# A change to a kernel

A Trainium2 kernel in Tile. Each change is traced through the code before it is run; then its result is given, and at the end why.

## The inputs

From the reference program:

~~~python
D_MODEL = 1024
BATCH = 1
SEQ = 256
DEPTH = 2
GRID_W = 64
CTX_LEN = 256
F32 = jnp.float32
N_EVEN = (DEPTH + 1) // 2
N_ODD = DEPTH // 2
A_HEADS = 4
A_DK = 128
A_DV = 128
A_WIDTH = A_HEADS * A_DK
A_CHUNK = 64
A_IN = 5 * A_WIDTH
B_HEADS = 8
B_KV_HEADS = 2
B_HEAD_DIM = 64
B_QW = B_HEADS * B_HEAD_DIM
B_KVW = B_KV_HEADS * B_HEAD_DIM
B_IN = B_QW + 2 * B_KVW
B_WINDOW = 128
B_BLOCK = 128
ROPE_BASE = 10000.0
EVEN_IN = A_IN + B_IN
EVEN_OUT = A_HEADS * A_DV + B_QW
C_GROUP = 16
C_GROUPS = 32
C_WIDTH = C_GROUP * C_GROUPS
C_STATE = 64
R_HEADS = 8
R_HEAD = 64
R_WIDTH = R_HEADS * R_HEAD
R_LORA_W = 64
R_LORA_A = 64
R_LORA_G = 128
R_SPLITS = (R_WIDTH, R_WIDTH, R_WIDTH, R_LORA_W, R_LORA_W, R_LORA_A, R_LORA_A, R_LORA_G)
R_IN = sum(R_SPLITS)
ODD_IN = C_WIDTH + R_IN
ODD_OUT = C_WIDTH + R_WIDTH
D_FF = 2816
N_EXPERTS = 8
TOP_K = 2
E_FF = 2816
DEEPNORM_ALPHA = (2 * DEPTH) ** 0.25
DEEPNORM_BETA = (8 * DEPTH) ** -0.25
LN_EPS = 1e-5
RWKV_GN_EPS = 64e-5
~~~

The reference program's inputs, by name, type and shape:

~~~text
x: float32 [1, 256, 1024]
c: float32 [1, 1024]
ctx: float32 [1, 256, 1024]
c_ctx: float32 [1024]
ada_w: float32 [2, 1024, 6144]
ada_b: float32 [2, 6144]
ln_g: float32 [2, 2, 1024]
ln_b: float32 [2, 2, 1024]
ev_w_in: float32 [1, 1024, 3328]
ev_w_out: float32 [1, 1024, 1024]
hg_lb: float32 [1, 512]
hg_norm_g: float32 [1, 512]
attn_sink: float32 [1, 8]
ffn_w_gate: float32 [1, 1024, 2816]
ffn_w_up: float32 [1, 1024, 2816]
ffn_w_down: float32 [1, 2816, 1024]
od_w_in: float32 [1, 1024, 2432]
od_w_out: float32 [1, 1024, 1024]
s5_lam_re: float32 [1, 2, 32, 64]
s5_lam_im: float32 [1, 2, 32, 64]
s5_log_dt: float32 [1, 2, 32]
s5_b_re: float32 [1, 32, 64, 16]
s5_b_im: float32 [1, 32, 64, 16]
s5_c_re: float32 [1, 32, 16, 64]
s5_c_im: float32 [1, 32, 16, 64]
s5_d: float32 [1, 512]
s5_glu_w: float32 [1, 512, 512]
rwkv_mu: float32 [1, 1920]
rwkv_w0: float32 [1, 2, 512]
rwkv_w2: float32 [1, 2, 64, 512]
rwkv_a0: float32 [1, 2, 512]
rwkv_a2: float32 [1, 2, 64, 512]
rwkv_g2: float32 [1, 128, 512]
rwkv_k_k: float32 [1, 512]
rwkv_k_a: float32 [1, 512]
rwkv_r_k: float32 [1, 8, 64]
rwkv_ln_g: float32 [1, 512]
rwkv_ln_b: float32 [1, 512]
moe_router_w: float32 [1, 1024, 8]
moe_router_b: float32 [1, 8]
moe_w_gate: float32 [1, 8, 1024, 2816]
moe_w_up: float32 [1, 8, 1024, 2816]
moe_w_down: float32 [1, 8, 2816, 1024]
~~~

## The kernel

This version passes the check below. Parts that the changes do not touch are left out, as marked.

~~~python
from contextlib import ExitStack
import numpy as np
import concourse.bass as bass
import concourse.tile as tile
from concourse import mybir
F32 = mybir.dt.float32
F32R = mybir.dt.float32r
I32 = mybir.dt.int32
U32 = mybir.dt.uint32
AF = mybir.ActivationFunctionType
OP = mybir.AluOpType
AX = mybir.AxisListType
PSUM = bass.MemoryType.PSUM
D = 1024
KB = 8
T = 512
FF = 2816
FB = 22
NE = 8
MRAW = 8
# ... lines 21 to 26 stand in the diff
    return np.ascontiguousarray(w.reshape(kk // 128, 128, n // 128, 128).transpose(2, 1, 0, 3))
def _pairs(w):
    kk, n = w.shape
    return np.ascontiguousarray(w.reshape(kk // 256, 2, 128, 2, n // 2).transpose(3, 0, 2, 1, 4))
def _cols(v):
    return np.ascontiguousarray(v.reshape(-1, 128).T)
def layout(inp):
    a = {}
    f = {k: np.asarray(v) for k, v in inp.items()}
    a["xc"] = np.concatenate([f["ctx"][0], f["x"][0]], 0).reshape(4, 128, D).transpose(1, 0, 2)
    a["cond"] = np.stack([f["c_ctx"].reshape(KB, 128).T, f["c"][0].reshape(KB, 128).T], -1)
    aw = f["ada_w"].reshape(2, KB, 128, 12, 512)
    a["ada_w"] = aw.transpose(0, 3, 2, 1, 4)
# ... lines 40 to 77 left out
    units = []
# ... lines 79 to 99 left out
def constants():
# ... lines 101 to 118 left out
    inv = (np.float32(10000.0) ** (-np.arange(16, dtype=np.float32) / np.float32(16))).astype(np.float32)
    ang = np.concatenate([(pos // 64).astype(np.float32)[:, None] * inv,
                          (pos % 64).astype(np.float32)[:, None] * inv], -1)
# ... lines 122 to 141 left out
class Build:
    def __init__(self, tc, a, stop=None, dumps=None):
# ... lines 144 to 146 left out
        self.lo_turn, self.lo_every, self.busy = 0, 2, 0
    def dump(self, name, ap):
        if self.dumps is not None and name in self.a:
# ... lines 150 to 152 left out
    def tr(self, out, in_):
        p = in_.shape[0]
        self.nc.tensor.transpose(out, in_, self.ident[:p, :p])
# ... lines 156 to 161 left out
    def split(self, pool, raw, shape, tag, bufs=None):
# ... lines 163 to 165 left out
        self.lo_turn = (self.lo_turn + 1) % self.lo_every
# ... lines 167 to 172 left out
    def rstd(self, pool, var, n, eps, op=OP.add):
# ... lines 174 to 179 left out
        for _ in range(3):
# ... lines 181 to 185 left out
        raw = self.wraw.tile([128, kb, 128] if kb else [128, 2, 512], F32, name="wraw", tag="wraw")
# ... lines 187 to 191 left out
    def gemm(self, out, raw, xh, xl, order=None):
# ... lines 193 to 195 left out
        for n, k in enumerate(order):
# ... lines 197 to 200 left out
    def rows(self, out, raws, act, tiles, first=True, last=True):
        for j, (n, raw) in enumerate(raws):
# ... lines 203 to 209 left out
    def gate_rows(self, pool, m, c, streams=(0, 1), bank=None):
        g = pool.tile([128, len(streams), D], F32, name="gb", tag="gb", bufs=1)
        for i, s in enumerate(streams):
            for h in range(2):
                pt = (bank or self.psum_tp)()
                for k in range(4):
                    col = m[:, c + h * 4 + k, s:s + 1]
                    self.tr(pt[:, k * 128:k * 128 + 128], col.to_broadcast([128, 128]))
                self.nc.scalar.copy(g[:, i, h * 512:h * 512 + 512], pt)
        return g
    def add_rows(self, pool, t, h, p, g, alpha=None, bufs=2):
# ... lines 221 to 224 left out
        if alpha is None:
# ... lines 226 to 228 left out
    PHASES = dict(mixers=dict(mm="A", tp="B", mx="C", ax="D"), dense=dict(mm="DADAD", tp="C", mx="C", ax="B"),
                  keys=dict(mm="DADAD", mx="CBC"), units=dict(mm="D", tp="C", mx="ABA"), tail=dict(mm="CCDD", tp="ABA", mx="ABA", ax="D"))
# ... lines 231 to 243 left out
    def psum_ax(self, name=None):
        return self.bank("ax", name)
    def run(self):
        tc, nc, a = self.tc, self.nc, self.a
        with ExitStack() as es:
            self.es = es
            self.per = es.enter_context(tc.tile_pool(name="per", bufs=1))
# ... lines 251 to 256 left out
            if self.stop == 'rwkv':
                self.open_x()
                self.phase("dense")
                with tc.tile_pool(name="adap", bufs=1) as self.adap:
                    self.ada_bufs = 2
                    for _ in self.early():
                        pass
                    e1, m = ExitStack(), self.mod[1]
                    pool = tc.tile_pool(name="hp1", bufs=1)
                self.hp = e1.enter_context(pool)
                with tc.tile_pool(name="hraw", bufs=1) as hr:
# ... lines 268 to 282 left out
    def setup(self):
# ... lines 284 to 290 left out
        self.scol = per.tile([128, KB, 2], F32, name="scol")
        nc.scalar.activation(self.scol, self.cond, AF.Silu)
        self.sc32 = per.tile([128, KB, 32], F32, name="sc32")
        nc.gpsimd.memset(self.sc32, 0.0)
        nc.vector.tensor_copy(self.sc32[:, :, 0:2], self.scol)
        self.sel = per.tile([128, 2], F32, name="sel")
        nc.gpsimd.dma_start(self.sel, a["c_sel"])
        self.adab = per.tile([128, 2, 48], F32, name="adab")
        nc.gpsimd.dma_start(self.adab, a["ada_b"].rearrange("l p n -> p l n"))
# ... lines 300 to 306 left out
        self.mod = [per.tile([128, 48, 2], F32, name=f"mod{l}") for l in range(2)]
    def ada(self, l, chunks):
        nc, a = self.nc, self.a
        for n in chunks:
            p = self.psum_ax()
            for s in range(4):
                raw = self.adap.tile([128, 2, 512], F32, name="adaw", tag="adaw", bufs=self.ada_bufs)
                nc.sync.dma_start(raw, a["ada_w"][l, n, :, s * 2:s * 2 + 2])
                for k in range(2):
                    kk = s * 2 + k
                    g = kk % 4 * 32
                    self.mm(p[g:g + 32], self.sc32[:, kk], raw[:, k], s < 2, s >= 2)
                if s < 3:
                    yield
            row = self.adap.tile([128, 512], F32, name="adar", tag="adar", bufs=1)
            self.evac(row, p)
            yield
            q = self.psum_ax()
            for b in range(4):
                self.mm(q[:, b * 2:b * 2 + 2], row[:, b * 128:b * 128 + 128], self.sel, True, True)
            m = self.mod[l][:, n * 4:n * 4 + 4]
            qv = q[:, 0:8].rearrange("p (b s) -> p b s", s=2)
# ... lines 329 to 334 stand in the diff
    def make_h(self, hs, rawp, tiles, scale, bias, streams=(0, 1), raws=None, bank=None):
        nc = self.nc
        V = nc.vector
        lo_, hi_ = streams[0] * 256, streams[-1] * 256 + 256
        nt = hi_ - lo_
        for k in range(KB):
            p = (bank or self.psum_tp)()
            for t in range(nt // 128):
                tt = lo_ // 128 + t
                self.tr(p[:, t * 128:t * 128 + 128], tiles[tt // 2][:, tt % 2, k * 128:k * 128 + 128])
            raw = rawp.tile([128, nt], F32, name="hraw", tag="hraw", bufs=512 // nt * 2 if raws is None else KB)
            for i, s in enumerate(streams):
                r, q = (x[:, i * 256:i * 256 + 256] for x in (raw, p))
                if k % 2:
                    nc.scalar.activation(r, q, AF.Identity, scale=scale(k, s), bias=bias(k, s))
                else:
                    V.tensor_scalar(r, q, scale(k, s), bias(k, s), op0=OP.mult, op1=OP.add)
            if raws is not None:
# ... lines 353 to 361 left out
    def layer0(self):
        tc, nc, a = self.tc, self.nc, self.a
        m = self.mod[0]
# ... lines 365 to 367 left out
        self.adap = e1.enter_context(tc.tile_pool(name="adap", bufs=1))
        self.ada_bufs = 10
# ... lines 370 to 373 left out
        for _ in self.ada(0, [2, 3, 0, 1]):
            pass
        hs = self.make_h(self.new_h(), xp, x0, lambda k, s: m[:, 8 + k, s:s + 1], lambda k, s: m[:, k, s:s + 1], bank=self.psum_ax)
        e1.close()
        yes = ExitStack()
        yp = yes.enter_context(tc.tile_pool(name="yp", bufs=1))
        self.yT = [tuple(yp.tile([128, 512], F32R, name=f"y{n}{b}") for n in "hl") for b in range(KB)]
        self.adap = e2.enter_context(tc.tile_pool(name="adap", bufs=1, side="right"))
        self.ada_bufs = 2
        mp = e2.enter_context(tc.tile_pool(name="mp", bufs=4, side="right"))
# ... lines 384 to 390 left out
        next(attn)
        fill = self.ada(0, [4, 5, 6, 7, 8, 9, 10, 11])
# ... lines 393 to 396 left out
        def ahead():
            for _ in attn:
                pass
            out.extend([self.psum_mm(), self.psum_mm(), self.psum_ax(), self.psum_ax()])
            for n in (0, 2, 3):
                self.rows(out, [w_out(0, n)], act, range(4), n == 0, False)
        for h in range(4):
            for _ in self.gla_head(mp, h, block, ahead if h == 3 else None):
                turn += 1
                if turn % 2 == 0:
                    next(attn, None)
                else:
                    next(fill, None)
                next(fill, None)
        for _ in fill:
# ... lines 412 to 415 left out
        lp = e2.enter_context(tc.tile_pool(name="lnp", bufs=1, side="right"))
# ... lines 417 to 421 left out
        self.adap = e2.enter_context(tc.tile_pool(name="adap", bufs=1, side="right"))
        self.ada_bufs = 2
        self.wsp.append(e2.enter_context(tc.tile_pool(name="wsq", bufs=2, side="right")))
        fill = self.early()
        hs, norm, tail = self.norm(lp, 0, 0, m, 24)
        def second(raws, act, g, alpha):
            out = [self.psum_mm() for _ in range(4)]
# ... lines 429 to 462 left out
        self.lo_every = 1000
        parts = [(0, 4), (4, 10), (10, 16), (16, 22)]
        for n, (f0, f1) in enumerate(parts):
            for f in range(f0, f1):
                if f >= 2:
                    mid(f, *up(f, slice(0, 512))[0])
                next(tail, None)
                next(fill, None)
                next(fill, None)
            if n == 0:
                for _ in tail:
                    pass
                g = self.gate_rows(lp, m, 40)
                self.lo_every = 2
            if n == 3:
                hs, norm, tail = self.norm(lp, 0, 1, self.mod[1], 0)
            for h in range(2):
# ... lines 480 to 483 left out
                out = [self.psum_mm() for _ in range(4)]
                for j in pairs:
                    self.rows(out, [w_down(h, j)], act.get, range(4), j == f0 // 2, j == f1 // 2 - 1)
                    next(fill, None)
                    next(fill, None)
                for t in range(4):
                    self.add_rows(lp, t, h, out[t], g[:, t // 2], None if n else ALPHA)
            if n == 2:
                for _ in fill:
                    pass
        for _ in tail((2, 3)):
# ... lines 495 to 502 left out
    def to_y(self, b, raw, cols=slice(None)):
# ... lines 504 to 536 left out
    def gla_head(self, mp, h, block, ahead=None):
# ... lines 538 to 542 left out
        nc.scalar.activation(q, pq, AF.Tanh, scale=0.5)
# ... lines 544 to 600 left out
        S = [{}, {}]
# ... lines 602 to 616 left out
        yield
        p = block(16 + h)
        gs = t2("gg", 1)
        nc.scalar.activation(gs, p, AF.Tanh, scale=0.5)
        V.scalar_tensor_tensor(gs, gs, 1.0, p, op0=OP.add, op1=OP.mult)
        po = self.psum_mx()
        for c in range(4):
            cs = slice(c * 128, c * 128 + 128)
            todo = [(att[:, cs], v[:, c])]
            todo += [(qp[d][:, cs], S[d][c]) for d in range(2) if c in S[d]]
            for n, (l, r) in enumerate(todo):
                self.mm(po[:, cs], l, r, n == 0, n == len(todo) - 1)
# ... lines 629 to 633 left out
        for c in range(4):
            cs = slice(c * 128, c * 128 + 128)
            nc.scalar.activation(sq[:, cs], o[:, cs], AF.Square, scale=2.0 ** -8, accum_out=ss[:, c:c + 1])
# ... lines 637 to 646 left out
        yield
    def attention(self, mp, block):
# ... lines 649 to 651 left out
        for j in (4, 0, 1, 2, 3):
# ... lines 653 to 655 left out
            pr = self.psum_ax()
# ... lines 657 to 662 left out
            if j == 4:
# ... lines 664 to 667 left out
                for c in range(4):
                    self.tr(pt[:, c * 128:c * 128 + 128], vT[:, c * 128:c * 128 + 128])
# ... lines 670 to 672 left out
        yield
        h2 = lambda g: slice(g * 64, g * 64 + 64)
        for qt in range(4):
# ... lines 676 to 678 left out
            for j in range(4):
                ps = [self.psum_ax() for _ in range(2)]
# ... lines 681 to 686 left out
                st = mp.tile([128, 4, 2], F32, name="ast", tag="ast", bufs=3)
                es = []
                for g in range(2):
                    V.tensor_reduce(st[:, 0, g:g + 1], ps[g][:, :nk * 128], axis=AX.X, op=OP.max, negate=True)
                    V.scalar_tensor_tensor(st[:, 1, g:g + 1], st[:, 0, g:g + 1], 0.125, self.nsink[:, g * 4 + j:g * 4 + j + 1],
                                           op0=OP.mult, op1=OP.min)
                    e = mp.tile([128, 512], F32, name="ae", tag="ae", bufs=3)
                    nc.scalar.activation(e[:, :nk * 128], ps[g][:, :nk * 128], AF.Exp, bias=st[:, 1, g:g + 1], scale=0.125,
                                         accum_out=st[:, 2, g:g + 1])
                    es.append(e)
                V.tensor_add(st[:, 3], self.sink[:, j::4], st[:, 1])
                nc.scalar.activation(st[:, 3], st[:, 3], AF.Exp)
                V.tensor_add(st[:, 2], st[:, 2], st[:, 3])
                V.reciprocal(st[:, 2], st[:, 2])
                dg = mp.tile([128, 2, 128], F32, name="adg", tag="adg", bufs=2)
                V.tensor_mul(dg, self.ident[:, None, :].to_broadcast([128, 2, 128]), st[:, 2, :, None].to_broadcast([128, 2, 128]))
                ets = []
                for g in range(2):
                    pt = self.psum_ax()
# ... lines 706 to 710 left out
                po = self.psum_ax()
# ... lines 712 to 715 left out
                yield
    def residual(self, rp, p, b, gate, streams=(0, 1), alpha=ALPHA):
        nc = self.nc
        z = rp.tile([128, 512], F32, name="z", tag="z", bufs=bufs)
        lo, hi = streams[0] * 2, streams[-1] * 2 + 2
        for s in streams:
            nc.scalar.activation(z[:, s * 256:s * 256 + 256], p[:, s * 256:s * 256 + 256], AF.Copy, scale=gate(s))
        pt = self.psum_tp()
        for t in range(lo, hi):
            self.tr(pt[:, t * 128:t * 128 + 128], z[:, t * 128:t * 128 + 128])
        for s in streams:
# ... lines 727 to 729 left out
    def norm(self, lp, l, i, m, c0, raws=None, rawp=None, factor=None):
# ... lines 731 to 739 left out
        hs = self.new_h() if raws is None else None
        def norm(s):
            xt = [self.x[s][:, t] for t in range(2)]
            st = lp.tile([128, 2, 2, 6], F32, name="bst", tag="bst", bufs=2)
            mv = lp.tile([128, 2, 2], F32, name="mv", tag="mv", bufs=2)
            for c in range(2):
                for t in range(2):
                    V.bn_stats(st[:, t, c], xt[t][:, c * 512:c * 512 + 512])
            for t in range(2):
                V.bn_aggr(mv[:, t], st[:, t])
# ... lines 750 to 753 left out
            nc.scalar.activation(xt[0], xt[0], AF.Identity, bias=nb[:, 0:1], scale=rs[:, 0:1])
            self.make_h(hs, rawp or lp, self.x, lambda k, s: sc[:, 0, k, s:s + 1], lambda k, s: sc[:, 1, k, s:s + 1], (s,), raws)
        def tail(tiles=range(4)):
# ... lines 757 to 759 left out
            if factor is not None:
                nc.gpsimd.tensor_scalar(gb, gb, factor, None, op0=OP.mult)
            for c in (0, 512):
                for t in tiles:
# ... lines 764 to 766 left out
                    yield
        return hs, norm, tail
    def layer1(self, hs, e1):
        tc, nc, a = self.tc, self.nc, self.a
        m = self.mod[1]
        self.phase("keys")
        yes = ExitStack()
        yp = yes.enter_context(tc.tile_pool(name="yp1", bufs=1, side="right"))
        eA = ExitStack()
        rA = eA.enter_context(tc.tile_pool(name="rA", bufs=1, side="right"))
        self.s_y, self.r_y = (tuple(yp.tile([128, 4, 256], F32R, name=f"{b}y{n}", tag=f"y{n}", bufs=2) for n in "hl") for b in "sr")
        e5 = ExitStack()
        rB = e5.enter_context(tc.tile_pool(name="rB", bufs=1, side="right"))
# ... lines 780 to 785 left out
        def u_block(q):
            p = block(q)
            u = rV.tile([128, 8, 64], F32, name="uT", tag="uT", bufs=2)
            nc.scalar.copy(u, p.rearrange("p (c j) -> p j c", j=8))
            du = self.dram.tile([128, 8, 64], F32, name=f"du{q}")
            nc.sync.dma_start(du, u)
            self.d_u.append(du)
        prep = self.rwkv_in(e1, rA, rB, block)
        self.lo_every = 2
        for n in (14, 0, 1, 12, 13):
            prep(n)
        self.lo_every = 1
        e6 = ExitStack()
        self.rwkv_prep(rA, e6.enter_context(tc.tile_pool(name="rC", bufs=1, side="right")), prep)
        e6.close()
        e7 = ExitStack()
        ra = e7.enter_context(tc.tile_pool(name="ruA", bufs=1, side="right"))
        rV = e1.enter_context(tc.tile_pool(name="rV", bufs=1))
        e6 = ExitStack()
        self.rwkv_inverse(e6)
        e6.close()
        for i in range(1, 4):
            prep(8 + i)
        self.lo_every = 2
        prep(2), prep(3)
        self.rwkv_values(rV)
# ... lines 812 to 821 stand in the diff
        self.phase("units")
        e6 = ExitStack()
        ru = e6.enter_context(tc.tile_pool(name="ru", bufs=1, side="right"))
        rL = e6.enter_context(tc.tile_pool(name="rL", bufs=1, side="right"))
        em = ExitStack()
# ... lines 827 to 841 stand in the diff
                for h in range(2):
                    nc.sync.dma_start(self.wo[:, h], a["od_w_out"][h, 0])
            if n == 7:
                self.rwkv_finish(ru, yp, 0)
            next(s5, None), next(s5, None)
        for _ in s5:
            pass
        e3.close()
        if self.stop == "rwkv":
            self.rwkv_finish(ru, yp, 1)
            for b, y in (("s", self.s_y), ("r", self.r_y)):
                for q in (0, 3):
                    o = ru.tile([128, 256], F32, name="dbg", tag="dbg", bufs=1)
# ... lines 855 to 860 left out
        self.lnp = em.enter_context(tc.tile_pool(name="lnp1", bufs=1))
        mp = em.enter_context(tc.tile_pool(name="moe", bufs=1))
# ... lines 863 to 866 left out
        next(out)
        self.rwkv_finish(ru, yp, 1)
        for e in (e6, e7, e5, eA):
            e.close()
        self.yp = yp
        self.mraw = em.enter_context(tc.tile_pool(name="mraw", bufs=1, side="right"))
# ... lines 873 to 875 left out
        kp = em.enter_context(tc.tile_pool(name="mk", bufs=1, side="right"))
# ... lines 877 to 887 left out
    def out_proj(self, op, m):
# ... lines 889 to 892 left out
        for t, pieces in enumerate(self.TILES):
# ... lines 894 to 896 left out
        out = [[self.psum_mm() for _ in range(2)] for _ in range(2)]
# ... lines 898 to 916 left out
        yield
        ws = {(n, h): weights(n, h) for h in range(2) for n in (2, 3)}
        for h in range(2):
            for t in range(2):
                for n in (2, 3):
                    product(n, h, t, ws[n, h])
                self.add_rows(op, 2 + t, h, out[t][h], g[:, 0], ALPHA, 1)
        yield
    def early(self):
# ... lines 926 to 932 stand in the diff
                yield
        for _ in ops:
            yield
        es.close()
    def cmul(self, pool, outr, outi, ar, ai, br, bi, shape, tag, eng=None):
        e = eng or self.nc.vector
        n = int(np.prod(shape[1:]))
        def tmp(i):
            t = pool.tile([shape[0], n], F32, name=f"{tag}{i}", tag=f"{tag}{i}", bufs=1)
# ... lines 942 to 950 left out
        if outr is None:
# ... lines 952 to 954 left out
    def s5_params(self, sp):
        nc, a = self.nc, self.a
        V = nc.vector
        one = lambda n, shape: sp.tile(shape, F32, name=n, bufs=1)
# ... lines 959 to 974 left out
        ki = sp.tile([128, 32], I32, name="s5k", bufs=1)
# ... lines 976 to 1039 left out
        for n in (1, 2, 4):
            b = lambda ri: pw[:, ri, :, n:n + 1].to_broadcast([128, 32, n])
            self.cmul(sp, pw[:, 0, :, n + 1:2 * n + 1], pw[:, 1, :, n + 1:2 * n + 1], pw[:, 0, :, 1:n + 1], pw[:, 1, :, 1:n + 1],
                      b(0), b(1), [128, 32, n], f"pw{n}_")
# ... lines 1044 to 1046 left out
        for i in range(3):
            self.cmul(sp, u[:, 0], u[:, 1], u[:, 0], u[:, 1], u[:, 0], u[:, 1], [128, 32], "us_")
        up = one("s5up", [128, 6, 2, 32])
        for i in range(6):
            V.tensor_copy(up[:, i], u)
            if i < 5:
                self.cmul(sp, u[:, 0], u[:, 1], u[:, 0], u[:, 1], u[:, 0], u[:, 1], [128, 32], "us_")
# ... lines 1054 to 1072 left out
        self.cmul(sp, Bb[:, 0], Bb[:, 1], cv(0), cv(1), bv(0), bv(1), [128, 16, 2, 16], "bb_")
# ... lines 1074 to 1081 left out
    def s5_ops(self, sp):
        nc, a = self.nc, self.a
        V = nc.vector
        C, dcol, pw, up, Bb, Bst, rh = self.s5_params(sp)
        yield
# ... lines 1087 to 1089 left out
        for e in range(8):
            to, half = self.s5_dram[e // 2], e % 2
            ps = slice(e * 2, e * 2 + 2)
            E = sp.tile([128, 3, 4, 64], F32, name="s5E", bufs=1)
            V.memset(E[:, 0, :, 0:1], 1.0)
            V.memset(E[:, 1, :, 0:1], 0.0)
            for i in range(6):
                n = 1 << i
                b = lambda ri: up[:, i, ri, e * 4:e * 4 + 4, None].to_broadcast([128, 4, n])
                self.cmul(sp, E[:, 0, :, n:2 * n], E[:, 1, :, n:2 * n], E[:, 0, :, 0:n], E[:, 1, :, 0:n], b(0), b(1),
# ... lines 1100 to 1103 left out
            yield
            ca = sp.tile([128, 2, 2, 2, 9, 16], F32, name="ca", bufs=1)
            wb = sp.tile([128, 2, 2, 2, 128], F32, name="wb", bufs=1)
            for d in range(2):
# ... lines 1108 to 1110 left out
                t1, t2, t3, t4 = self.cmul(sp, None, None, cv(0), cv(1), pv(0), pv(1), [128, 2, 9, 16], "bb_")
# ... lines 1112 to 1117 left out
                ba = sp.tile([128, 2, 2, 16, 8], F32, name="ba", bufs=1)
                bo = lambda ri: ba[:, ri].rearrange("p a h j -> p a j h")
                self.cmul(sp, bo(0), bo(1), bv(0), bv(1), pj(0), pj(1), [128, 2, 8, 16], "bb_")
                yield
# ... lines 1122 to 1143 left out
    def s5(self, sp, yp):
# ... lines 1145 to 1148 left out
        for e in range(8):
# ... lines 1150 to 1193 left out
            todo = []
# ... lines 1195 to 1248 left out
    def rwkv_in(self, e1, rA, rB, block):
        nc, a, tc = self.nc, self.a, self.tc
        V = nc.vector
        rp = e1.enter_context(tc.tile_pool(name="rin", bufs=1))
# ... lines 1253 to 1270 left out
        def prep(n):
            lat = n < 4 or n == 14
            out = self.r_r[:, n] if n < 4 else self.r_k[:, n - 4] if n < 8 else self.r_v[:, n - 8] if n < 12 else (tw, ta, tg)[n - 12]
            p = block(4 + n, lat)
            self.turn ^= 1
            xp = xps[self.turn]
            ss = slice(1, 2) if lat else slice(0, 2)
            nt = 256 if lat else 512
            nc.scalar.copy(xp[:, ss, 1:257], p[:, 512 - nt:].rearrange("p (s t) -> p s t", t=256))
            t = rp.tile([128, 2, 256], F32, name="rsh", tag="rsh", bufs=2)
            o = out.rearrange("p (s t) -> p s t", t=256)
            if n not in (2, 3):
                V.tensor_add(t[:, ss], xp[:, ss, 0:256], xp[:, ss, 2:258])
                nc.scalar.activation(o, xp[:, ss, 1:257], AF.Copy, scale=mu[:, 1, n:n + 1])
                V.scalar_tensor_tensor(o, t[:, ss], mu[:, 2, n:n + 1], o, op0=OP.mult, op1=OP.add)
            else:
                nc.gpsimd.tensor_add(t[:, ss], xp[:, ss, 0:256], xp[:, ss, 2:258])
                nc.scalar.activation(t[:, ss], t[:, ss], AF.Copy, scale=mu[:, 2, n:n + 1])
                nc.scalar.activation(o, xp[:, ss, 1:257], AF.Copy, scale=mu[:, 1, n:n + 1])
                nc.gpsimd.tensor_add(o, o, t[:, ss])
            if n == 12:
                nc.scalar.activation(tw, tw, AF.Tanh)
            if n == 14:
                nc.scalar.activation(tg, tg, AF.Tanh, scale=0.5)
                V.tensor_scalar(tg, tg, 0.5, 0.5, op0=OP.mult, op1=OP.add)
        return prep
    def rwkv_prep(self, rA, rp, prep):
# ... lines 1298 to 1375 left out
        def products(i, kk, parts):
            for d, (aa, ex, en) in enumerate(parts):
                X = rp.tile([128, 8, 4, 64], F32, name="rX", tag="rX", bufs=2)
# ... lines 1379 to 1382 left out
                V.scalar_tensor_tensor(X[:, :, 2, 1:], kko[:, :, 1:], -0.5, ch(ex)[:, :, :63], op0=OP.mult, op1=OP.mult)
                V.tensor_scalar(X[:, :, 2, 0:1], kko[:, :, 0:1], -0.5, None, op0=OP.mult)
                pg = self.psum_mx().rearrange("p (c t) -> p c t", t=64)
                for c in range(8):
                    for h in range(2):
                        hr = slice(h * 64, h * 64 + 64)
                        self.mm(pg[hr, c], X[hr, c, 0], X[hr, c, 2], True, True)
# ... lines 1390 to 1392 left out
                nc.scalar.activation(aa, aa, AF.Identity, scale=ka[:, 0, i:i + 1], bias=ka[:, 1, i:i + 1])
                nc.gpsimd.tensor_mul(ch(aa), ch(aa), od(k[:, i], d))
                nc.gpsimd.tensor_mul(X[:, :, 1], ch(aa), ch(en))
                nc.scalar.copy(X[:, 4:, 3], od(ex, d)[:, 4:])
                V.tensor_copy(self.r_last[:, d, :, i:i + 1], ch(ex)[:, :, 63:64])
                dx = self.d_x[d][:, :, i].rearrange("c p x -> p c x")
                nc.sync.dma_start(dx[:, :4, :192], X[:, :4, :3].rearrange("p c s t -> p c (s t)"))
                nc.sync.dma_start(dx[:, 4:], X[:, 4:].rearrange("p c s t -> p c (s t)"))
        prep(4)
        parts = [decays(0)]
        prep(5)
        kk = [keys(0)]
        for i in range(4):
            if i < 3:
                parts.append(decays(i + 1))
                if i == 2:
                    self.lo_every = 1000
                prep(6 + i)
                kk.append(keys(i + 1))
            products(i, kk[i], parts[i])
    def rwkv_values(self, rB):
        nc = self.nc
        v = self.r_v
        self.d_v = [self.dram.tile([T, 512], F32, name=f"drv{d}") for d in range(2)]
        ch = lambda ap: ap.rearrange("p i (c t) -> p i c t", t=64)
        for t in range(4):
            rev = rB.tile([128, 4, 128], F32, name="rvr", tag="rvr", bufs=2)
            vt = v[:, :, t * 128:t * 128 + 128]
            nc.scalar.copy(ch(rev), ch(vt)[:, :, :, ::-1])
            for d, x in enumerate((vt, rev)):
                pt = self.psum_mx()
                for i in range(4):
                    self.tr(pt[:, i * 128:i * 128 + 128], x[:, i])
                o = rB.tile([128, 512], F32, name="rvo", tag="rvo", bufs=2)
                nc.scalar.copy(o, pt)
                nc.sync.dma_start(self.d_v[d][t * 128:t * 128 + 128], o)
    TILES = [[(slice(0, 128), 64, 192)], [(slice(0, 64), 0, 64), (slice(64, 128), 192, 256)]]
    PLACE = {5: (0, slice(0, 64)), 6: (0, slice(64, 128)), 4: (1, slice(0, 64)), 7: (1, slice(64, 128))}
    def rwkv_gates(self, rV, rB):
        nc, a = self.nc, self.a
        V = nc.vector
        k, r, g2, col, bd = self.r_k, self.r_r, self.r_g2, self.rcol, self.bd
        fc = rB.tile([128, 2, 2, 512], F32, name="rfc", tag="rv", bufs=1)
        self.r_f, self.r_c = fc[:, 0], fc[:, 1]
        ln = [rB.tile([128, 512], F32, name=f"rln{n}", tag=f"rt{n}", bufs=1) for n in range(2)]
        for n in range(2):
            nc.gpsimd.dma_start(ln[n], a["rw_ln"][:, n * 512:n * 512 + 512].to_broadcast([128, 512]))
        for i in range(4):
            V.scalar_tensor_tensor(k[:, i, 256:], r[:, i], col[:, 2, i:i + 1], k[:, i, 256:], op0=OP.mult, op1=OP.mult)
        for n, pieces in enumerate(self.TILES):
            pg, pb = self.psum_mm(), self.psum_mx()
            f, c = self.r_f[:, n], self.r_c[:, n]
            for rows, t0, t1 in pieces:
                nc.sync.dma_start(c[rows], self.d_v[0][256 + t0:256 + t1])
                self.mm(pg[rows], self.r_tg[:, t0:t1], g2, True, True)
                for i in range(4):
                    self.mm(pb[rows, i * 2:i * 2 + 2], k[:, i, 256 + t0:256 + t1], bd[:, ::64], True, True)
            b = rV.tile([128, 8], F32, name="rbt", tag="rbt", bufs=2)
            nc.scalar.copy(f, pg)
            nc.scalar.copy(b, pb[:, :8])
            hv = lambda x: x.rearrange("p (h v) -> p h v", v=64)
            V.tensor_mul(hv(c), hv(c), b[:, :, None].to_broadcast([128, 8, 64]))
            nc.gpsimd.tensor_add(c, c, ln[1])
            nc.gpsimd.tensor_mul(c, c, f)
            nc.gpsimd.tensor_mul(f, f, ln[0])
    def rwkv_inverse(self, es):
        nc = self.nc
        V = nc.vector
        rp = es.enter_context(self.tc.tile_pool(name="rinv", bufs=1, side="right"))
# ... lines 1462 to 1472 left out
        for m in (2, 4, 8, 16):
            nb = 32 // m
            step = 2 * m * 65
            def view(s0, t0, ns, nt):
                full = Mf[:, s0 * 64 + t0:]
                ap = full[:, 0:1]
                return bass.AP(tensor=ap.tensor, offset=ap.offset, ap=[ap.ap[0], [step, nb], [64, ns], [1, nt]])
# ... lines 1480 to 1503 left out
    def unit_tiles(self, pool, apart=False):
        lk = pool.tile([128, 2, 4, 64], F32, name="lk", tag="lk", bufs=3 if apart else 6)
        zh = pool.tile([128, 4, 128], F32, name="zh", tag="zh", bufs=3 if apart else 6)
        return lk, zh
    def unit_before(self, i, d, rp, lk, zh, zp=None):
# ... lines 1509 to 1516 left out
        X = rp.tile([128, 4, 256], F32, name="uX", tag="uX", bufs=2)
        n = 256 if lat else 192
        nc.sync.dma_start(X[:, :, :n], self.d_x[d][ch][:, :, :n])
# ... lines 1520 to 1524 left out
        if lat:
# ... lines 1526 to 1528 left out
            nc.gpsimd.tensor_mul(R, X[:, :, 192:256], r)
            nc.gpsimd.tensor_copy(X[:, :, 192:256], R)
            z = zp.tile([128, 4, 2, 64], F32, name="uz", tag="uz", bufs=6)
            for h in range(2):
                pg = p128(f"gram{d}{i}")
                for p in range(4):
                    self.mm(pg[:, p], X[h2(h), p, 0:128], X[h2(h), p, 128:256], True, True)
                V.tensor_mul(lk[h2(1 - h), h], pg[hi, :, 0:64], bc(tri[hi, 0]))
                V.tensor_mul(z[:, :, h], pg[:, :, 64:128], bc(tri[:, 1 + d]))
        else:
            pg = p128(f"gram{d}{i}")[:, :, :64]
            for p in range(4):
                for h in range(2):
                    self.mm(pg[h2(1 - h), p], X[h2(h), p, 64:128], X[h2(h), p, 128:192], True, True)
            for h in range(2):
                V.tensor_mul(lk[h2(1 - h), h], pg[h2(1 - h)], bc(tri[h2(1 - h), 0]))
        if i < 7:
# ... lines 1546 to 1550 left out
            for p in range(4):
                self.mm(pt[:, p], X[:, p, 0:128], dl[:, p], True, True)
            nc.scalar.copy(zh, pt)
        return lk, z, zh, R
    def unit_inverse(self, rp, i, d):
        nc = self.nc
        ch = self.SEQ[d][i]
        Y = rp.tile([128, 4, 64], F32, name="uY", tag="uY", bufs=4)
        W = rp.tile([128, 4, 32], F32, name="uW", tag="uW", bufs=2)
        nc.scalar.dma_start(W, self.d_w[d, ch].rearrange("i p t -> p i t"))
        nc.scalar.dma_start(Y, self.d_y[d, ch].rearrange("i p t -> p i t"))
        pi = self.psum_mx(f"pi{d}{i}")[:, :256].rearrange("p (n a b) -> p n a b", n=2, a=4)
        pb = rp.tile([128, 4, 32], F32, name="uP", tag="uP", bufs=2)
        for h in range(2):
            r, o = slice(h * 64 + 32, h * 64 + 64), slice(h * 64, h * 64 + 32)
            for p in range(4):
                self.mm(pi[o, 0, p], W[r, p], Y[r, p, 32:64], True, True)
            self.evac(pb[o], pi[o, 0])
        for h in range(2):
            o = slice(h * 64, h * 64 + 32)
            for p in range(4):
# ... lines 1572 to 1578 stand in the diff
        h2 = lambda h: slice(h * 64, h * 64 + 64)
        lo, hi = h2(0), h2(1)
        p64 = lambda n: self.psum_mm(n)[:, :256].rearrange("p (a b) -> p a b", b=64)
        heads = [(p, h) for p in range(4) for h in range(2)]
        new_state = lambda: rp.tile([128, 2, 4, 64], F32, name="uT", tag="uT", bufs=6)
# ... lines 1584 to 1592 stand in the diff
        def outputs(i, Ss, vus):
            for d in range(2):
                n, rows = self.PLACE[self.SEQ[d][i]]
                z, X, S, vu = before[i, d][1], before[i, d][3], Ss[d], vus[d]
                for h in range(2):
                    po = self.psum_mx(f"po{d}{i}")[:, :256].rearrange("p (a b) -> p a b", b=64)
                    for p in range(4):
                        self.mm(po[rows, p], z[:, p, h], vu[:, p, h], True, False)
                        self.mm(po[rows, p], X[h2(h), p], S[h2(h), h, p], False, True)
# ... lines 1602 to 1607 left out
        for i in range(8):
# ... lines 1609 to 1618 left out
            for d in range(2):
                lk, S = before[i, d][0], state[d]
# ... lines 1621 to 1627 left out
            for d in range(2):
                pz = p64(f"pz{d}{i}")
                for h in range(2):
                    for p in range(4):
                        self.mm(pz[h2(h), p], inv[i, d][h2(h), p], Rs[d][h2(h), p], True, True)
                    (V.tensor_copy if h else nc.scalar.copy)(vus[d][lo, :, h], pz[h2(h)])
            if not last:
                for d in range(2):
                    zh, S, dec = before[i, d][2], state[d], self.r_last[:, d, self.SEQ[d][i]]
# ... lines 1637 to 1651 left out
                for d in range(2):
                    inv[i + 1, d] = self.unit_inverse(rp, i + 1, d)
# ... lines 1654 to 1660 left out
            yield
        outputs(*left)
    def rwkv_finish(self, rp, yp, n):
# ... lines 1664 to 1666 left out
        st = rp.tile([128, 8, 6], F32, name="ost", tag="ost", bufs=1)
        mv = rp.tile([128, 8, 2], F32, name="omv", tag="omv", bufs=1)
        for h in range(8):
            V.bn_stats(st[:, h], o[:, h])
            V.bn_aggr(mv[:, h], st[:, h])
# ... lines 1672 to 1679 left out
        for i in range(4):
            self.tr(pt[:, i * 128:i * 128 + 128], o[:, i * 128:i * 128 + 128])
# ... lines 1682 to 1704 left out
    def moe_route(self, mp, op, kp, m, out):
        nc, a = self.nc, self.a
        V = nc.vector
        before = kp.tile([128, 128], F32, name="before")
        nc.gpsimd.dma_start(before, a["c_before"])
        one = kp.tile([128, 1], F32, name="one")
        nc.gpsimd.memset(one, 1.0)
        on = one.to_broadcast([128, 128])
# ... lines 1713 to 1716 left out
        next(out)
        def norm(t):
            x = self.x[1][:, t]
            st = op.tile([128, 2, 6], F32, name="st", tag="st", bufs=2)
            mv = op.tile([128, 2], F32, name="mv", tag="mv", bufs=2)
            for h in range(2):
                V.bn_stats(st[:, h], x[:, h * 512:h * 512 + 512])
            V.bn_aggr(mv, st)
# ... lines 1725 to 1727 left out
            nc.scalar.activation(x[:, 512:], x[:, 512:], AF.Identity, bias=nb, scale=rs)
            V.tensor_scalar(x[:, :512], x[:, :512], mv[:, 0:1], rs, op0=OP.subtract, op1=OP.mult)
            raw = op.tile([128, KB, 128], F32, name="hraw", tag="wo", bufs=3)
            for h in range(2):
                p = self.psum_tp()
                for k in range(4):
                    kk = h * 4 + k
                    self.tr(p[:, k * 128:k * 128 + 128], x[:, kk * 128:kk * 128 + 128])
                for k in range(4):
                    kk = h * 4 + k
                    ks = slice(k * 128, k * 128 + 128)
                    if h:
                        nc.scalar.activation(raw[:, kk], p[:, ks], AF.Identity, scale=self.sc[:, 0, kk:kk + 1], bias=self.sc[:, 1, kk:kk + 1])
# ... lines 1741 to 1743 left out
        def router(t):
            raw = raws[t]
            pl = self.psum_ax()
# ... lines 1747 to 1756 left out
            pr = self.psum_ax()
            if t:
                self.mm(pr[:, 0:NE], on, sel[:, 0], True, False)
            self.mm(pr[:, 0:NE], before, sel[:, t], t == 0, True)
            pl = self.place[:, t]
            V.scalar_tensor_tensor(pl, pr[:, 0:NE], 1000.0, sel[:, t], op0=OP.add, op1=OP.mult)
        def by_rows(t):
            raw = raws[t]
            th, tl = (kp.tile([128, D], F32R, name=f"ht{n}{t}") for n in "hl")
            for h in range(2):
                hs = slice(h * 512, h * 512 + 512)
                p = self.psum_tp()
                for k in range(4):
                    self.tr(p[:, k * 128:k * 128 + 128], raw[:, h * 4 + k])
# ... lines 1771 to 1778 left out
        self.phase("units")
# ... lines 1780 to 1857 left out
        raw = pool.tile([128, 2048], F32, name="mraw", tag="mraw", bufs=self.ring.count(pool))
        self.nc.sync.dma_start(raw, self.a["moe_w"][e, n])
        return raw
    def expert(self, e, hg, back, ahead=(), todo=None, between=None):
# ... lines 1862 to 1864 left out
        todo = todo or {}
        def unit(n):
            raw = ahead.pop(0) if ahead else self.moe_load(e, n)
            if e == 0 and n == 3:
                self.lo_every = LOE
            halves = []
            for h in range(2):
                halves.append(self.split_m(raw[:, h * 1024:h * 1024 + 1024]))
            return [[x[n_] for x in halves] for n_ in range(2)]
# ... lines 1874 to 1897 left out
        before = None
        for c in range(6):
# ... lines 1900 to 1919 left out
            before = (c, (ah, al))
        down(*before)
        ys = []
        def scale():
# ... lines 1924 to 1941 left out
    def moe(self, tc, m, ahead, nxt):
        nc, a = self.nc, self.a
        V = nc.vector
        self.lo_every = 1
        scale = put = None
        self.gate2(self.mw, m)
        for e in range(NE):
            todo, cur = {}, nxt
# ... lines 1950 to 1959 left out
            scale, put = self.expert(e, *cur, ahead if e == 0 else (), todo, scale)
        gb = self.norm_factors(3)
        room = lambda: self.mx.tile([128, 2, D], F32, name="o", tag="mraw", bufs=1)
# ... lines 1963 to 1975 left out
    def norm_out(self, t, gb, o):
# ... lines 1977 to 1979 left out
        st = self.lnp.tile([128, 2, 6], F32, name="bst2", tag="bst2", bufs=2)
# ... lines 1981 to 2018 left out
~~~

## The check

Each version is built for the chip and then run in the instruction-level simulator with its race detector on. The run must end, and the outputs must be finite and agree with the reference within bounds. A version can fail by a data race, a semaphore race, a deadlock, NaN or inf, wrong values, a read of memory that it has not written, or a refusal by the build. The simulator fills memory that was never written with NaN and refuses most reads of bytes that still belong to an earlier tile. Tile gives a tile its slot at its first write; tiles of one tag take their slots in the order in which the code first writes them, while other ready work may be reordered; a deadlock over slots is found when the kernel is built.

## Change 1, to the kernel above

~~~diff
--- before.py
+++ after.py
@@ -21,6 +21,7 @@
 MWW = 5
 LOE = 3
 BUSY = 5
+ORDER = "uuuuuuigssssss"
 ALPHA = 4.0 ** 0.25
 def _blocks(w):
     kk, n = w.shape
@@ -329,6 +330,35 @@
             nc.vector.scalar_tensor_tensor(m, qv, 1.0 if n // 2 in (1, 4) else 0.0,
                                            self.adab[:, l, n * 4:n * 4 + 4, None].to_broadcast([128, 4, 2]),
                                            op0=OP.add, op1=OP.add)
+            yield
+    def ada_sums(self, l, chunks, streams, eng):
+        nc, a = self.nc, self.a
+        ns = len(streams)
+        for n in chunks:
+            e = eng(n)
+            acc = self.adap.tile([128, ns, 512], F32, name="adas", tag="adar" if ns == 1 else "adas", bufs=1)
+            for s in range(4):
+                raw = self.adap.tile([128, 2, 512], F32, name="adaw", tag="adaw", bufs=self.ada_bufs)
+                nc.sync.dma_start(raw, a["ada_w"][l, n, :, s * 2:s * 2 + 2])
+                for k in range(2):
+                    for i, st in enumerate(streams):
+                        col = self.scol[:, s * 2 + k, st:st + 1]
+                        if s == 0 and k == 0:
+                            nc.scalar.activation(acc[:, i], raw[:, k], AF.Copy, scale=col)
+                        else:
+                            e.scalar_tensor_tensor(acc[:, i], raw[:, k], col, acc[:, i], op0=OP.mult, op1=OP.add)
+                if s < 3:
+                    yield
+            yield
+            m = self.mod[l][:, n * 4:n * 4 + 4]
+            for i, st in enumerate(streams):
+                q = self.psum_ax()
+                for b in range(4):
+                    self.tr(q[:, b * 128:b * 128 + 128], acc[:, i, b * 128:b * 128 + 128])
+                t = self.adap.tile([128, 4], F32, name="adat", tag="adat", bufs=2)
+                nc.vector.reduce_sum(t, q.rearrange("p (b k) -> p b k", k=128), axis=AX.X)
+                nc.vector.scalar_tensor_tensor(m[:, :, st], t, 1.0 if n // 2 in (1, 4) else 0.0,
+                                               self.adab[:, l, n * 4:n * 4 + 4], op0=OP.add, op1=OP.add)
             yield
     def new_h(self):
         return [tuple(self.hp.tile([128, 512], F32R, name=f"h{n}", tag=f"h{n}", bufs=KB) for n in "hl") for _ in range(KB)]
@@ -812,10 +842,6 @@
         self.lo_every = 1
         for q in range(4):
             u_block(q)
-        before = {}
-        for n in range(6):
-            before[n // 2, n % 2] = self.unit_before(n // 2, n % 2, ra, *self.unit_tiles(ra))
-        self.rwkv_gates(ra, rB)
         self.lo_every = 2
         e1.close()
         self.wes.close()
@@ -827,15 +853,26 @@
         self.mx = em.enter_context(tc.tile_pool(name="mx", bufs=1))
         e3 = ExitStack()
         sp = e3.enter_context(tc.tile_pool(name="sp", bufs=1))
+        s5 = self.s5(sp, yp)
+        before, inv = {}, {}
+        n = 0
+        for what in ORDER:
+            if what == "u":
+                before[n // 2, n % 2] = self.unit_before(n // 2, n % 2, ra, *self.unit_tiles(ra))
+                n += 1
+            elif what == "g":
+                self.rwkv_gates(ra, rB)
+            elif what == "i":
+                for u in ((0, 0), (0, 1)):
+                    inv[u] = self.unit_inverse(ru, *u)
+            else:
+                next(s5)
         rk = rB.tile([128, 4, T], F32, name="rk2", tag="rk", bufs=1)
         view = lambda t: (t.rearrange("p (h a b) -> p h a b", h=2, a=4), t.rearrange("p (a b) -> p a b", a=4))
         room = [(view(rk[:, 2 * n])[0], view(rk[:, 2 * n + 1])[1]) for n in range(2)]
         tw, ta = (rB.tile([128, T], F32, name=f"{n}2", tag=n, bufs=1) for n in ("rt0", "rt1"))
         room.append((view(tw)[0], view(ta)[1]))
-        units = self.rwkv_units(ra, ru, before, lambda n: room[n - 6] if n < 9 else self.unit_tiles(rL if n < 12 else ra, n < 12))
-        s5 = self.s5(sp, yp)
-        for _ in range(6):
-            next(s5)
+        units = self.rwkv_units(ra, ru, before, inv, lambda n: room[n - 6] if n < 9 else self.unit_tiles(rL if n < 12 else ra, n < 12))
         for n, _ in enumerate(units):
             if n == 5:
                 self.wo = self.mx.tile([128, 2, 2, 512], F32, name="wo0", tag="mraw", bufs=1)
@@ -926,7 +963,11 @@
         es = ExitStack()
         sp = es.enter_context(self.tc.tile_pool(name="sq", bufs=1, side="right"))
         ops = self.s5_ops(sp)
-        for n, _ in enumerate(self.ada(1, [2, 3, 0, 1, 4, 5, 6, 7, 8, 9, 10, 11])):
+        def fill():
+            yield from self.ada(1, [2, 3, 0, 1])
+            yield from self.ada_sums(1, range(4, 12), (1,), lambda n: nc.gpsimd if n % 2 else nc.vector)
+        nc = self.nc
+        for n, _ in enumerate(fill()):
             yield
             if n % 2:
                 next(ops, None)
@@ -1572,7 +1613,7 @@
                 self.mm(pi[o, 1, p], W[o, p], pb[o, p], True, True)
             self.evac(Y[o, :, 32:64], pi[o, 1])
         return Y
-    def rwkv_units(self, ra, rp, done, room):
+    def rwkv_units(self, ra, rp, done, inv, room):
         nc = self.nc
         V = nc.vector
         O = self.r_O = rp.tile([128, 2, 512], F32, name="rO", bufs=1)
@@ -1584,9 +1625,6 @@
         state = [new_state() for _ in range(2)]
         todo = [(i, d) for i in range(8) for d in range(2)]
         before = dict(done)
-        inv = {}
-        for u in todo[:2]:
-            inv[u] = self.unit_inverse(rp, *u)
         def ahead(n0, n1):
             for n in range(n0, n1):
                 before[todo[n]] = self.unit_before(*todo[n], ra, *room(n), rp)
~~~

### Trace

**Step 1. The hunks.**
- Constant: `ORDER = "uuuuuuigssssss"`, which is six u, one i, one g, six s.
- New `ada_sums`: SBUF tags `adaw`, `adar`, `adat`, one `psum_ax` tile per stream, and columns of `self.mod[l]`.
- `layer1`: the six `unit_before` calls and `rwkv_gates(ra, rB)` leave the place before `e1.close()`. They reappear after `phase("units")`, with `unit_inverse` for (0,0) and (0,1) and the six `next(s5)`.
- `early`: chunks 4 to 11 of layer 1 go through `ada_sums`, stream 1 only, alternating Vector and GpSimd.
- `rwkv_units`: takes `inv` as an argument and loses its own first two inverses.

**Step 2. Is the arithmetic of `ada_sums` the old product?** The layout gives `ada_w[l, n, p, k, c]` as weight row k·128+p, column n·512+c. `scol[p, k, st]` is silu of condition row k·128+p. For s=0, k=0 the ACTIVATE writes `acc[:, 0] = raw[:, 0] * col`. The next seven `scalar_tensor_tensor` calls add kk = 1 to 7; the last is s=3, k=1, kk=7. Eight terms cover 1024 rows, leaving a sum over partitions.

The four transposes put `acc[p, b*128+j]` at `q[j, b*128+p]`. `reduce_sum` over the innermost 128 gives `t[j, b]`, shape [128, 4]. The last line adds the 1.0 (n = 8, 9) and `adab[:, 1, n*4+b]`, and stores to `m[:, b, 1]`. The old path stored `q[:, b*2+s]` at the same place with the same terms. Stream 1 is `c` in `a["cond"]`, stacked second. The values agree.

**Step 3. Slots and banks of `ada_sums`.** `acc` is [128, 1, 512] fp32, 2048 bytes, the size of `row` under the same `adar` tag with bufs=1. Chunk 4 writes it after the transposes of chunk 5's predecessor in code order, and likewise through chunk 11, so the single slot always frees first. That sentence is loose: chunk 4's write follows chunk 1's reads of `row`, and chunk 5's follows chunk 4's transposes. `adaw` keeps `ada_bufs`, 2 here; each raw has its two reads before the raw two later is loaded. `adat` adds 2×16 bytes before padding. `q` uses all 2 KiB of one bank: `q.rearrange("p (b k) -> p b k", k=128)` reads 512 fp32, all written by four transposes. Each transpose only overwrites disjoint columns, so clearing accumulate bits does no harm.

**Step 4. Legal operands?** A Copy ACTIVATE with a [128,1] scale already occurs in `prep`. The transposes take fp32 SBUF into PSUM. The reduction reads one PSUM input on Vector, and the final addition has only SBUF operands. GpSimd gets `acc`, `raw` and `col`, all SBUF, so the no-PSUM rule of the Trainium skill's PSUM page is kept. Is `scalar_tensor_tensor` itself accepted on GpSimd? Printed GpSimd work includes `tensor_scalar`, `tensor_mul`, `tensor_add`, never this form. The Trainium skill does not say; it stays an open build risk. In-place `acc` is element for element on the same partitions, so one Q7 core reads only its own earlier results, and Tile orders the engines through tile accesses.

**Step 5. Stream 0 of `mod[1]`, columns 16 to 47, now has no writer.** Who reads it? `norm(lp, 0, 1, self.mod[1], 0)` takes scale and shift; those are columns 0 to 15, still written for both streams by `ada(1, [2, 3, 0, 1])`. Later, `out_proj` adds with `g[:, 0]` to tiles `2 + t`, a one-stream gate. `moe_route` uses `self.x[1]` and `self.sc[:, 0, kk:kk + 1]`, which has no stream index. The bodies that form `sc`, `g` and `gate2` are left out. The printed consumers concern only stream 1; no printed read reaches an unwritten column.

**Step 6. Generator pacing in `early`.** `ada` yields 3 + 1 + 1 per chunk, and `ada_sums` also yields 3 + 1 + 1. The 12 chunks give 60 steps as before, so `next(ops)` and its draining are unchanged. `nc` is assigned before `fill()` is iterated, so the lambda finds it.

**Step 7. Moved `unit_before`.** n = 0, 1 make (0,0), (0,1); n = 5 makes (2,1). Each still takes `lk` and `zh` from `ra`, six slots each, all filled by n = 5. `room` later supplies n = 6 to 8 from `rk2`, `rt0`, `rt1`. The PSUM helpers run in phase units, where `ahead` already runs the same function after `e1.close()`. Its inputs `d_x` and `r_last` were written earlier in `products`. Does opening `ru` and `rL` before `ra` gets its tiles break the pool stack? `yp1` receives `s_y` only after `rA` is opened above it, so late tiles in a lower pool are already handled.

**Step 8. Moved gates.** `fc` takes tag `rv` after `rwkv_values` has read `r_v`. `ln` takes `rt0`/`rt1`, and `tw`, `ta` of `room` come after g in the code, as `rk2` does after the gates' reads of `k`. Order on each one-slot tag therefore remains old reader, gates, room. `pg` and `pb` use D and A/B banks, both defined for units.

The gates now read `r_tg`, `r_g2`, `rcol`, `bd` after `e1.close()`. `rwkv_in` opens `rin` on `e1`, but also receives `rA` and `rB`, which stay open until after the units. The allocations are left out, so which pool holds them is undecided. `r_k`'s tag `rk` and `r_v`'s tag `rv` are shown in `rB`.

**Step 9. `i` and `s`.** `unit_inverse(ru, ...)` uses the same pool as before, since `rwkv_units(ra, ru, ...)` passed `ru`. Two `uY` of four slots are held; the loop refills `inv[i + 1, d]`, so at most four live. `d_w` and `d_y` come from `rwkv_inverse`, called earlier. The six `next(s5)` still precede the first step of `units`, whose body starts only at iteration. `before` and `inv` are filled by then, and `before = dict(done)` copies all six.

**Step 10. Weighing.** The printed lines show matching values, slot orders without a cycle, and writers for each printed read. The riskiest new accesses are the gates' reads after `e1.close()` and the GpSimd `scalar_tensor_tensor`, neither closed fully by a printed line. For the stream-1 results, `m[:, :, st]` with st=1 and the one-stream `g[:, 0]` close the main question. A pass is forecast, with a build refusal as the chief alternative.

Verdict before the run: it passes the check (chance of passing: 69 in 100).

### Result

The version was refused by the build.

~~~text
ValueError: I-5533: Engine Pool is invalid for TensorScalarPtr instruction. Must be DVE. A scalar_tensor_tensor runs only on the Vector engine (DVE), and the compiler refuses the program. Use nc.vector.scalar_tensor_tensor
  line 518, in layer0: next(fill, None)
  line 970, in early: for n, _ in enumerate(fill()):
  line 968, in fill: yield from self.ada_sums(1, range(4, 12), (1,), lambda n: nc.gpsimd if n % 2 else nc.vector)
  line 349, in ada_sums: e.scalar_tensor_tensor(acc[:, i], raw[:, k], col, acc[:, i], op0=OP.mult, op1=OP.add)
~~~

## Why change 1 failed

Another version passed the same check. Against the failing version:

~~~diff
--- before.py
+++ after.py
@@ -21,7 +21,8 @@
 MWW = 5
 LOE = 3
 BUSY = 5
-ORDER = "uuuuuuigssssss"
+MIX = "pppppvuqqqq"
+ORDER = "uuuuuigssssss"
 ALPHA = 4.0 ** 0.25
 def _blocks(w):
     kk, n = w.shape
@@ -346,7 +347,11 @@
                         if s == 0 and k == 0:
                             nc.scalar.activation(acc[:, i], raw[:, k], AF.Copy, scale=col)
                         else:
-                            e.scalar_tensor_tensor(acc[:, i], raw[:, k], col, acc[:, i], op0=OP.mult, op1=OP.add)
+                            if e is nc.gpsimd:
+                                nc.scalar.activation(raw[:, k], raw[:, k], AF.Copy, scale=col)
+                                e.tensor_add(acc[:, i], acc[:, i], raw[:, k])
+                            else:
+                                e.scalar_tensor_tensor(acc[:, i], raw[:, k], col, acc[:, i], op0=OP.mult, op1=OP.add)
                 if s < 3:
                     yield
             yield
@@ -834,14 +839,25 @@
         e6 = ExitStack()
         self.rwkv_inverse(e6)
         e6.close()
-        for i in range(1, 4):
-            prep(8 + i)
-        self.lo_every = 2
-        prep(2), prep(3)
-        self.rwkv_values(rV)
-        self.lo_every = 1
-        for q in range(4):
-            u_block(q)
+        before, inv = {}, {}
+        def unit():
+            n = len(before)
+            u = n // 2, n % 2
+            before[u] = self.unit_before(*u, ra, *self.unit_tiles(ra))
+        blocks = iter([9, 10, 11, 2, 3])
+        us = iter(range(4))
+        for what in MIX:
+            self.lo_every = 1
+            if what == "u":
+                unit()
+            elif what == "p":
+                n = next(blocks)
+                self.lo_every = 1 if n > 3 else 2
+                prep(n)
+            elif what == "v":
+                self.rwkv_values(rV)
+            else:
+                u_block(next(us))
         self.lo_every = 2
         e1.close()
         self.wes.close()
@@ -854,12 +870,9 @@
         e3 = ExitStack()
         sp = e3.enter_context(tc.tile_pool(name="sp", bufs=1))
         s5 = self.s5(sp, yp)
-        before, inv = {}, {}
-        n = 0
         for what in ORDER:
             if what == "u":
-                before[n // 2, n % 2] = self.unit_before(n // 2, n % 2, ra, *self.unit_tiles(ra))
-                n += 1
+                unit()
             elif what == "g":
                 self.rwkv_gates(ra, rB)
             elif what == "i":
@@ -965,7 +978,7 @@
         ops = self.s5_ops(sp)
         def fill():
             yield from self.ada(1, [2, 3, 0, 1])
-            yield from self.ada_sums(1, range(4, 12), (1,), lambda n: nc.gpsimd if n % 2 else nc.vector)
+            yield from self.ada_sums(1, range(4, 12), (1,), lambda n: nc.gpsimd if n % 3 == 0 else nc.vector)
         nc = self.nc
         for n, _ in enumerate(fill()):
             yield
~~~

The new `ada_sums` takes its engine from a lambda, `nc.gpsimd if n % 2 else nc.vector`, over `range(4, 12)`. Chunk 4 goes to Vector and is accepted. Chunk 5 picks `nc.gpsimd`: at s=0, k=0 it issues only `nc.scalar.activation(acc[:, i], raw[:, k], AF.Copy, scale=col)`, and at k=1 it issues `e.scalar_tensor_tensor(acc[:, i], raw[:, k], col, acc[:, i], op0=OP.mult, op1=OP.add)`. The build stops on the first such instruction traced with Engine Pool, through `early` inside `layer0`. The message does not name the chunk; chunk 5 follows from the loop. Left alone, chunks 5, 7, 9 and 11 would have issued seven each, 28 in all.

The deciding rule comes from the message: a `scalar_tensor_tensor` "runs only on the Vector engine (DVE)".

The repair branches on `e is nc.gpsimd`: ScalarE scales `raw[:, k]` in place, then `e.tensor_add` adds it into `acc`. That removes the refused form, so it is a cure and does not merely silence the check. The new lambda, `n % 3 == 0`, only reduces Pool's chunks to 6 and 9; alone it would still be refused.

On a chip. The build refuses this version, so no program exists and nothing reaches a chip.

The trace in hindsight. Step 4 reached the place and asked the right question, "Is `scalar_tensor_tensor` itself accepted on GpSimd?", then left it as "an open build risk". Step 10 forecast a pass over it, though the instruction is issued for certain from chunk 5 on. The assumption was that SBUF-only operands make the instruction legal on Pool; operand memory and instruction support are separate questions. The printed code gave the hint: `scalar_tensor_tensor` is printed many times, and before this change always on `V` or `nc.vector`. `prep` is the clearest case: for n of 2 and 3 its GpSimd branch splits the same multiply-add into `nc.gpsimd.tensor_add` and an `AF.Copy` scale on ScalarE.

Step 8 treats tags `rk` and `rv` as those of `r_k` and `r_v`, and says that they are shown in `rB`; the printed lines show only `rk2` and `rfc` under those tags, and none ties them to `r_k` or `r_v`. The recounts in steps 2, 3, 6 and 9 hold. No second fault was claimed.

To carry over. When a change picks the engine by a variable, check each instruction issued through it against what each chosen engine can issue, not only where its operands live; here `scalar_tensor_tensor` is Vector only.
